# A change to a kernel

A Trainium2 kernel in raw Bass. Each change is traced through the code before it is run; then its result is given, and at the end why.

## The inputs

From the reference program:

~~~python
D_MODEL = 1024
BATCH = 1
SEQ = 512
DEPTH = 2
HEAD_DIM = 64
GM_GROUPS = 4
GM_CHUNK = 128
GM_WIDTH = GM_GROUPS * HEAD_DIM
DA_HEADS = 4
DA_QK_DIM = HEAD_DIM // 2
DA_V_DIM = HEAD_DIM
DA_QK_WIDTH = DA_HEADS * 2 * DA_QK_DIM
DA_WIDTH = DA_HEADS * DA_V_DIM
NSA_HEADS = 8
NSA_KV_GROUPS = 2
NSA_WIDTH = NSA_HEADS * HEAD_DIM
NSA_KV_WIDTH = NSA_KV_GROUPS * HEAD_DIM
CMP_LEN = 32
CMP_STRIDE = 16
CMP_HIDDEN = 256
SLC_LEN = 64
SLC_TOPK = 16
WIN = 512
FORCE_BONUS = 1000.0
Q_BLOCK = 128
SLC_Q_BLOCK = 64
D_FF = 2816
ROPE_THETA = 10000.0
EPS = 1e-6
N_MOD = 9
D_MIX = GM_WIDTH + DA_WIDTH + NSA_WIDTH
IN_WIDTHS = (GM_WIDTH, GM_WIDTH,
             DA_QK_WIDTH, DA_QK_WIDTH, DA_WIDTH,
             NSA_WIDTH, NSA_KV_WIDTH, NSA_KV_WIDTH, NSA_KV_WIDTH,
             NSA_KV_WIDTH, NSA_KV_WIDTH, NSA_KV_WIDTH, 3 * NSA_HEADS)
D_IN = 2 * GM_WIDTH + 2 * DA_QK_WIDTH + DA_WIDTH + NSA_WIDTH + 6 * NSA_KV_WIDTH + 3 * NSA_HEADS
DEPTH_2 = 1
D_MIX_2 = D_MODEL
def setup_inputs(seed=0):
    out = dict(first_inputs(seed))
    for name, value in second_inputs(seed + 1).items():
        if name != "x":
            out[name + "_2"] = value
    return out
def setup_inputs(seed=0):
    import zlib
    import numpy as np
    out = dict(_drawn_inputs(seed))
    spreads = {}
    factors = {'gm_ln_g': 5.217, 'da_lambda': 8.0, 'da_sub_g': 4.984, 'nsa_cmp_pe': 28.253}
    for name, (base, spread) in spreads.items():
        noise = np.random.default_rng([zlib.crc32(name.encode()), seed]).standard_normal(out[name].shape)
        drawn = base * np.exp(spread * noise) if base else spread * noise
        out[name] = __import__('jax').numpy.asarray(drawn.astype(out[name].dtype))
    for name, factor in factors.items():
        out[name] = (out[name] * factor).astype(out[name].dtype)
    return out
~~~

## The kernel

This version passes the check below. Parts that the changes do not touch are left out, as marked.

~~~python
import math
from contextlib import ExitStack
import numpy as np
import concourse.bass as bass
from concourse import mybir
F32 = mybir.dt.float32
U32 = mybir.dt.uint32
F32R = mybir.dt.float32r
BF16 = mybir.dt.bfloat16
ALU = mybir.AluOpType
ACT = mybir.ActivationFunctionType
X = mybir.AxisListType.X
P = 128
D = 1024
S = 512
L = 2
KD = D // P
TT = S // P
FF = 2816
KF = FF // P
HD = 64
# ... lines 22 to 27 left out
TOP = 16
PH = 8
NSEL = PH * TOP
C_IDENT, C_ONES, C_BLK, C_MASK, C_ROTD, C_ROTN = 0, 128, 256, 384, 512, 640
# ... lines 32 to 35 left out
P_BADA, P_NG, P_LNG, P_BS, P_SUBG, P_LAMV, P_PE, P_ALL = 0, 72, 96, 352, 608, 609, 737, 784
Q_CAW, Q_CAB, Q_NG, Q_NB, Q_PSC, Q_CCW, Q_L1G, Q_L1B, Q_FG, Q_ALL = 0, 62, 64, 66, 68, 70, 76, 84, 92, 112
GU, DQ, DK, NQ, KC, VC, KS, KW, NZ = 0, 2, 4, 6, 10, 12, 14, 15, 16
# ... lines 39 to 61 left out
def semaphores(nc, ctx, names, stage):
    sems = {}
    for n in names.split():
        n, _, many = n.partition("*")
        own = [ctx.enter_context(nc.semaphore(f"{stage}_{n}{k}" if many else f"{stage}_{n}")) for k in range(int(many or 1))]
        sems[n] = own if many else own[0]
    return sems
def zero(sp, sems):
    for own in sems.values():
        for s in own if isinstance(own, list) else [own]:
            sp.sem_clear(s)
class Handover:
    def __init__(self):
        self.before, self.now = None, None
    def take(self, nc, stage, names):
        ctx = ExitStack()
        self.now = (ctx, semaphores(nc, ctx, names, stage))
        return self.now[1]
    def zero_before(self, sp):
        if self.before is not None:
            zero(sp, self.before[1])
    def leave(self):
        if self.before is not None:
            self.before[0].close()
        self.before = self.now
def modulate(nc, T, link, n):
    c = slice(24 * n, 24 * n + 16)
    link(nc.vector.tensor_tensor(T.mod[:, c], T.raw[:, c], T.par[:, P_BADA + 24 * n:P_BADA + 24 * n + 16], ALU.add))
    link(nc.vector.scalar_tensor_tensor(T.gain[:, 8 * n:8 * n + 8], T.mod[:, 24 * n + 8:24 * n + 16], 1.0,
                                        T.par[:, P_NG + 8 * n:P_NG + 8 * n + 8], ALU.add, ALU.mult))
def modulate_gate(nc, T, link, n):
    c = slice(24 * n + 16, 24 * n + 24)
    link(nc.vector.tensor_tensor(T.mod[:, c], T.raw[:, c], T.par[:, P_BADA + 24 * n + 16:P_BADA + 24 * n + 24], ALU.add))
    if n != 1:
        link(nc.vector.tensor_scalar(T.mod[:, c], T.mod[:, c], 0.5, None, ALU.mult))
# ... lines 97 to 145 stand in the diff
            sp.dma_start(T.par[:, P_LNG:], T.d["par"][0][:, P_LNG:]).then_inc(M["lc_rest"], 16)
            sp.dma_start(T.q1[:, :], T.d["q1"]).then_inc(M["lc_rest"], 16)
            for n in (4, 5):
                sp.wait_ge(M["w_in"][n], 16)
            sp.wait_ge(M["lc_rest"], 32)
        @block.scalar
        def _(act):
            act.wait_ge(M["lc_col"], 16)
# ... lines 154 to 217 stand in the diff
                for j in range(TRIO):
                    nc.tensor.matmul(ps[:, j], T.whi[:, j, w], hh[:, k], start=k == 0, stop=False)
                    nc.tensor.matmul(ps[:, j], T.wlo[:, j, w], hh[:, k], start=False, stop=False)
# ... lines 221 to 241 stand in the diff
            link.add(nc.vector.memset(T.eps[:, 0:1], EPS))
            link.add(nc.vector.memset(T.eps[:, 1:2], LN_EPS))
# ... lines 244 to 282 stand in the diff
class Stream:
    def __init__(self, nc, T, M, first):
        self.nc, self.T, self.M, self.first = nc, T, M, first
    def ahead(self, sp=None, act=None, pool=None, pe=None):
        if sp is not None:
            for j in range(2):
                sp.sem_inc(self.M["w_in"][j], 32)
        if act is not None:
            act.sem_inc(self.M["w_hi"], 3)
        if pool is not None:
            pool.sem_inc(self.M["w_lo"], 5)
        if pe is not None:
            pe.sem_inc(self.M["w_mm"], 4)
    def load(self, sp, i, j):
        sp.wait_ge(self.M["w_lo"], i * 4 + j + 1)
        sp.dma_start(self.T.wraw[:, j % 2], self.T.d["wts"][self.first + i * 4 + j]).then_inc(self.M["w_in"][j % 2], 16)
    def landed(self, sp, n):
        sp.wait_ge(self.M["w_in"][n % 2], 16 * (n // 2) + 16)
    def round(self, act, i, j):
        act.wait_ge(self.M["w_in"][j % 2], i * 32 + 16 * (j // 2) + 16)
        act.wait_ge(self.M["w_mm"], i * 4 + j + 1)
        self.nc.scalar.activation(self.T.whi[:, j % 4], self.T.wraw[:, j % 2], ACT.Copy).then_inc(self.M["w_hi"], 1)
    def rest(self, pool, i, j):
        pool.wait_ge(self.M["w_hi"], i * 4 + j + 1)
        self.nc.gpsimd.tensor_tensor(self.T.wlo[:, j % 4], self.T.wraw[:, j % 2], self.T.whi[:, j % 4].bitcast(F32),
                                     ALU.subtract).then_inc(self.M["w_lo"], 1)
# ... lines 309 to 314 left out
    def slices(self, pe, i, j, out, xh, xl, k0, kt, first, last, x_split):
        pe.wait_ge(self.M["w_lo"], i * 4 + j + 3)
# ... lines 317 to 324 left out
    def pair(self, pe, out, xh, xl, x_hi, x_lo, n=0, done=0, order=range(KD)):
        pe.wait_ge(self.M["w_lo"], n + 4)
        for at, k in enumerate(order):
# ... lines 328 to 338 left out
def keep_busy(nc, T, pe, out, n, width=S):
    for _ in range(n):
        nc.tensor.matmul(out[:, 0:width], T.const[:, C_IDENT:C_IDENT + P], T.const[:, 0:width], start=True, stop=True,
                         skip_group_check=True)
HALVES = (slice(0, S // 2), slice(S // 2, S))
class Sums:
    def __init__(self, nc, T, M, acc, sq, ps):
        self.nc, self.T, self.M, self.acc, self.sq, self.ps = nc, T, M, acc, sq, ps
    def square(self, act, o, done):
        act.wait_ge(done, o + 1)
        if o >= 3:
            act.wait_ge(self.M["n_acc"], o - 2)
        out = self.acc if o == 0 else self.sq[:, o % 2]
        if o < KD - 1:
            self.nc.scalar.activation(out, self.T.xT[:, o], ACT.Square).then_inc(self.M["n_sq"], 1)
            return
        for a, t in enumerate(HALVES):
            act.wait_ge(done, o + 1 + a)
            self.nc.scalar.activation(out[:, t], self.T.xT[:, o, t], ACT.Square).then_inc(self.M["n_sq"], 1)
# ... lines 358 to 362 left out
    def total(self, pe, spare):
        pe.wait_ge(self.M["n_acc"], KD - 2)
        token_sums(self.nc, self.T, self.ps, self.acc, True, False)
        for a in range(2):
            pe.wait_ge(self.M["n_sq"], KD + a)
            mm = token_sums(self.nc, self.T, self.ps, self.sq[:, (KD - 1) % 2], False, a == 1, range(2 * a, 2 * a + 2))
        mm.then_inc(self.M["n_sum"], 1)
    def root(self, act):
        act.wait_ge(self.M["n_sum"], 1)
        self.nc.scalar.activation(self.T.root[:, :], self.ps[:, 0:TT], ACT.Sqrt, bias=self.T.eps[:, 0:1]).then_inc(self.M["n_root"], 1)
    def rstd(self, dve):
        dve.wait_ge(self.M["n_root"], 1)
        widen(self.nc, self.T, dve, self.M["n_rstd"])
    def spread(self, pe):
        spread(self.nc, self.T, pe, self.M["n_rstd"], self.T.psN)
def token_sums(nc, T, out, x, first, last, tiles=range(TT)):
    for t in tiles:
        mm = nc.tensor.matmul(out[:, t:t + 1], x[:, t * P:(t + 1) * P], T.const[:, C_ONES:C_ONES + 1],
                              start=first and t == 0, stop=last and t == TT - 1, skip_group_check=True)
    return mm
def widen(nc, T, dve, sem):
    nc.vector.reciprocal(T.inv[:, :], T.root[:, :]).then_inc(sem, 1)
    dve.wait_ge(sem, 1)
    wide = T.wide[:, :].rearrange("p (t m) -> p t m", t=TT)
    for a in range(2):
        nc.vector.tensor_copy(wide[:, 2 * a:2 * a + 2], T.inv[:, 2 * a:2 * a + 2].unsqueeze(2).to_broadcast([P, 2, P])
                              ).then_inc(sem, 1)
def spread(nc, T, pe, sem, out):
    for t in range(TT):
        pe.wait_ge(sem, t // 2 + 2)
        mm = nc.tensor.matmul(out[:, t * P:(t + 1) * P], T.wide[:, t * P:(t + 1) * P], T.const[:, C_IDENT:C_IDENT + P],
                              start=True, stop=True, skip_group_check=True)
    return mm
N_SEMS = "n_u n_hi n_lo "
def norm_split(nc, T, M, u, hi, lo, gain, shift, act=None, dve=None):
    slots = u.shape[1]
    for k in range(KD + 1):
        if act is not None and k < KD:
            act.wait_ge(M["n_u"], k + 1)
            nc.scalar.activation(hi[:, k], u[:, k % slots], ACT.Identity, bias=shift[:, k:k + 1]).then_inc(M["n_hi"], 1)
        if dve is not None:
            if k < KD:
                if slots == 2 and k >= 2:
                    dve.wait_ge(M["n_lo"], k - 1)
                nc.vector.scalar_tensor_tensor(u[:, k % slots], T.xT[:, k], gain[:, k:k + 1], T.psN[:, :],
                                               ALU.mult, ALU.mult).then_inc(M["n_u"], 1)
            if k:
                dve.wait_ge(M["n_hi"], k)
                nc.vector.scalar_tensor_tensor(lo[:, k - 1], u[:, (k - 1) % slots], shift[:, k - 1:k],
                                               hi[:, k - 1].bitcast(F32), ALU.add,
                                               ALU.subtract).then_inc(M["n_lo"], 1)
def split(nc, M, x, hi, lo, dve):
    for k in range(KD):
        dve.wait_ge(M["x_hi"], k + 1)
        nc.vector.tensor_tensor(lo[:, k], x[:, k], hi[:, k].bitcast(F32), ALU.subtract).then_inc(M["x_lo"], 1)
# ... lines 418 to 421 left out
def ffn(nc, T, layer, which):
    begun = layer == 0 and which == 0
    m = 2 * which
    shift, gain = T.mod[:, 24 * m:24 * m + 8], T.gain[:, 8 * m:8 * m + 8]
# ... lines 426 to 428 left out
    EARLY = 0 if which else 7
    ahead = which and layer + 1 < L
    col0, dots = (0, 16 * ahead) if which else (16 + 4 * EARLY, 56 - 4 * EARLY)
    mod_layer = layer + which
    split = ((3, 3, 3, 3, 2, 2, 0, 0) if ahead else (0,) * KD) if which else (4, 4, 4, 4, 4, 4, 4, 0)
    KL = 16
    with ExitStack() as ctx:
        sb = lambda n, s, t=F32: ctx.enter_context(nc.sbuf_tensor(n + T.tag + str(which), s, t))
        with ExitStack() as c2:
            wrow0 = c2.enter_context(nc.sbuf_tensor("m0_wrow" + T.tag + str(which), [P, 16, D], F32))
        ah = sb("f_ah", [P, KL, S], F32R)
        al = sb("f_al", [P, KL, S], F32R)
        with ExitStack() as c2:
            ahe = c2.enter_context(nc.sbuf_tensor("f_ahe" + T.tag + str(which), [P, KF - KL, S], F32R))
            ale = c2.enter_context(nc.sbuf_tensor("f_ale" + T.tag + str(which), [P, KF - KL, S], F32R))
        with ExitStack() as c2:
            erow = c2.enter_context(nc.sbuf_tensor("m_erow" + T.tag + str(which), [P, 2, 2, D], F32))
# ... lines 446 to 452 stand in the diff
        a32 = sb("f_a32", [P, 2, S])
        lt = sb("f_lt", [P, 16])
        some = sb("m_some", [P, 48])
        with ExitStack() as c2:
            hh = c2.enter_context(nc.sbuf_tensor("f_hh" + T.tag + str(which), [P, KD, S], F32R))
            hl = c2.enter_context(nc.sbuf_tensor("f_hl" + T.tag + str(which), [P, KD, S], F32R))
        wrow = sb("m_wrow", [P, 3, 2, D])
        prod = sb("m_prod", [P, D])
# ... lines 461 to 467 stand in the diff
        norm = (nc, T, M, sg, hh, hl, gain, shift)
        with nc.Block() as block:
            @block.sync
            def _(sp):
                T.sems.zero_before(sp)
                W.ahead(sp=sp)
                if begun:
                    for j in range(2):
                        sp.sem_inc(M["w_in"][j], 16)
                if EARLY:
                    def early(i, tiles):
                        for j in tiles:
                            W.load(sp, i, j)
                        for g in range(2):
                            sp.wait_ge(M["m_dot"], i * 4 + 2 * g - 1)
                            sp.dma_start(erow[:, g], T.d["ada"][mod_layer, i * 2 + 8 + g]).then_inc(M["m_early"][g], 16)
                    for g in range(2):
                        sp.dma_start(erow[:, g], T.d["ada"][mod_layer, 8 + g]).then_inc(M["m_early"][g], 16)
# ... lines 486 to 492 left out
                if ahead:
                    sp.dma_start(T.par[:, :], T.d["par"][layer + 1]).then_inc(M["f_par"], 16)
# ... lines 495 to 497 left out
                for o in range(KD):
                    while rows < dots // 2 and 2 * rows < sum(split[:o + 1]):
                        if rows < 3:
                            sp.wait_ge(M["w_mm"], UP + 4)
                        else:
                            sp.wait_ge(M["m_dot"], 4 * EARLY + 2 * (rows - 3) + 3)
                        sp.dma_start(wrow[:, rows % 3], T.d["ada"][mod_layer, col0 // 2 + rows]
                                     ).then_inc(M["m_row"][rows % 3], 16)
# ... lines 506 to 512 left out
            def _(pool):
                W.ahead(pool=pool)
                if begun:
                    pool.sem_inc(M["w_lo"], 1)
# ... lines 517 to 528 left out
            def _(act):
                W.ahead(act=act)
                if begun:
                    act.sem_inc(M["w_hi"], 1)
                else:
                    norm_split(*norm, act=act)
                def silu(i, g):
                    act.wait_ge(M["w_mm"], i * 4 + 2 * g + 5)
                    act.wait_ge(M["f_prod"], i * 2 + g + 1)
                    nc.scalar.activation(sg[:, g], ps[:, 2 * g], ACT.Silu).then_inc(M["f_silu"], 1)
# ... lines 539 to 589 left out
                dve.sem_inc(M["m_dot"], 1)
# ... lines 591 to 657 left out
def proj_mix(nc, T, layer):
    with ExitStack() as ctx:
        M = T.sems.take(nc, "proj_mix", N_SEMS + S_SEMS + "p_rope p_wt p_hi p_lo p_tmm p_tout z_act z_dve "
                                "r_w r_rot r_t1 r_rope r_ch r_var r_root r_tri r_vn r_gelu r_sq r_sg r_y r_sig "
                                "c_w1 c_pe c_zero c_mm1 c_silu c_turn c_hid c_mm2 c_k c_rot")
        sb = lambda n, s, t=F32: ctx.enter_context(nc.sbuf_tensor(n + T.tag, s, t))
        hh = sb("p_hh", [P, KD, S], F32R)
        hl = sb("p_hl", [P, KD, S], F32R)
# ... lines 666 to 686 left out
        psG = ctx.enter_context(nc.psum_tensor("c_psG" + T.tag, [P, S], F32))
        psK = T.psN[:, :].rearrange("p (n c) -> p n c", n=4)
        hidden, turned = psG[:, 0:256], psG[:, 256:512].rearrange("p (a k n) -> p a k n", a=2, k=2)
        act_rows = T.z[:, VC, 256:512]
        chunks = ((0, 512), (512, NTOK - 512))
        shift = T.mod[:, 24:32]
# ... lines 693 to 699 left out
        with nc.Block() as block:
# ... lines 701 to 721 left out
            def _(pool):
                W.ahead(pool=pool)
                def blocks(kv):
                    made = 8 * kv
                    for g in range(2):
                        pool.wait_ge(M["z_dve"], 2 * kv + g + 1)
                        src = T.z[:, (KC, VC)[kv] + g, :].rearrange("p (c l two) -> p l c two", two=2, l=8)
# ... lines 729 to 756 left out
            def _(act):
# ... lines 758 to 771 left out
                for s in range(ROPE0 + 1, PROJ_T + 1):
                    z = Z_ORDER[s - 1]
                    act.wait_ge(M["w_mm"], s + 4)
                    if z >= DQ:
                        scale = 32 ** -0.5 if DQ <= z < DK else 64 ** -0.5 if NQ <= z < NQ + 4 else 1.0
# ... lines 777 to 979 left out
def soft_attention(nc, T):
# ... lines 981 to 985 left out
    SLOTS, LAG = 4, 3
# ... lines 987 to 1000 left out
    with ExitStack() as ctx:
        M = T.sems.take(nc, "soft_attention", "a_s a_nm a_e a_rc a_pr a_ch a_t a_te a_td a_pv a_o "
                                "a_cs a_cm a_ce a_cp a_ct a_cte a_gate b_sq b_sum b_mean b_root b_wide b_mm b_y")
# ... lines 1004 to 1013 left out
        sq = sb("a_sq", [P, 2, S])
        root = sb("a_root", [P, 16])
        rstd = sb("a_rstd", [P, 16])
# ... lines 1017 to 1019 left out
        wide = sb("a_wide", [P, 16, HD])
# ... lines 1021 to 1027 left out
        with nc.Block() as block:
# ... lines 1029 to 1032 left out
            def _(pe):
# ... lines 1034 to 1062 left out
                def values(v):
# ... lines 1064 to 1071 left out
                    for k in range(i + 1):
                        for b in range(1 if da else 2):
                            for r in range(2):
                                c = TD + t * P + 64 * r if da else (TVS, TVW)[b] + 64 * r
                                prob = PT[:, v % 2, r, 0, k] if da else PT[:, v % 2, b, r, k]
                                mm = nc.tensor.matmul(psO[64 * r:64 * r + 64, i * P:(i + 1) * P],
# ... lines 1078 to 1080 left out
                                                      skip_group_check=True)
                    if not da and closes:
                        pe.wait_ge(M["a_cte"], t + 1)
                        mm = nc.tensor.matmul(psO[:, :], T.vcmp[:, :], ctp[:, :], start=False, stop=True,
                                              skip_group_check=True)
# ... lines 1086 to 1209 left out
                def weights(g):
                    da, t, i, s = place(g)
                    q = g % SLOTS
                    dve.wait_ge(M["a_e"], 2 * g + 2)
                    if da:
                        n = P * (i + 1)
                        first = 8 * t + 2 * i + s
                        link(nc.vector.reciprocal(rc[:, q, 1:2], sm[:, q, 1:2]))
                        link(nc.vector.tensor_scalar(rc[:, q, 1:2], rc[:, q, 1:2], nlam[:, 0:1],
                                                     den[:, first:first + 1], ALU.mult, ALU.mult))
                        nc.vector.scalar_tensor_tensor(pb[:, q, 0, 0:n], pb[:, q, 1, 0:n], rc[:, q, 1:2],
                                                       pb[:, q, 0, 0:n], ALU.mult, ALU.add).then_inc(M["a_pr"], 1)
                    else:
                        nc.vector.reciprocal(rc[:, q], sm[:, q]).then_inc(M["a_rc"], 1)
# ... lines 1224 to 1302 left out
        M = T.sems.take(nc, "out_proj", S_SEMS + Q_SEMS + "x_hi x_lo o_res o_pre")
# ... lines 1304 to 1306 left out
        sq = ctx.enter_context(nc.sbuf_tensor("o_sq" + T.tag, [P, 2, S], F32))
        pre = ctx.enter_context(nc.sbuf_tensor("o_pre" + T.tag, [P, 16], F32))
        W = Stream(nc, T, M, at)
        ps = ctx.enter_context(nc.psum_tensor("o_ps" + T.tag, [P, 4, S], F32))
# ... lines 1311 to 1369 left out
def second_mix(nc, T):
# ... lines 1371 to 1373 left out
    PADA, PADP, PADC = 32, 16, 2
# ... lines 1375 to 1377 left out
    scale = HD ** -0.5
# ... lines 1379 to 1389 left out
        M = T.sems.take(nc, "second_mix", S_SEMS + "x_f x_hi x_lo p_wt v_tmm z_act z_dve "
                                "v_w v_pad v_diag v_ch v_conv v_dmm v_dc v_win v_pool v_mu v_cen v_sq v_var v_root v_rcp "
                                "v_nrm v_sc v_y k_c k_s k_sig k_scan k_w k_t k_te k_pv k_o "
                                "o_first o_piv o_low o_res n_acc n_sqa l_part l_mu l_msb l_cen l_cp l_sq l_sum l_var l_pre l_root n_rstd")
# ... lines 1394 to 1400 left out
        sg = sb("m_sg", [P, 2, S])
        chs = sb("m_chs", [P, 2, S])
        stay = sb("k_stay", [P, 2, sum(widths)])
        take = sb("k_take", [P, 2, sum(widths)])
# ... lines 1405 to 1412 left out
        first = sb("v_first", [P, 2, 16])
# ... lines 1414 to 1419 left out
        psD = T.psN
# ... lines 1421 to 1431 left out
        def bank(name):
            return psZ[:, uses.index(name) % 2]
# ... lines 1434 to 1466 left out
                def turn(un):
                    hd, t, r, i, cols = place(un)
                    pe.wait_ge(M["k_w"], un + 1)
                    if un >= 2:
                        pe.wait_ge(M["k_te"], un - 1)
                    for k in range(i + 1):
                        mm = nc.tensor.transpose(psT[:, un % 2, k * P:(k + 1) * P],
                                                 take[:, hd % 2, starts[i] + k * P:starts[i] + (k + 1) * P], ident)
                    mm.then_inc(M["k_t"], 1)
# ... lines 1476 to 1603 left out
                def high(k):
                    nc.scalar.activation(xh[:, k], y[:, k], ACT.Copy).then_inc(M["x_hi"], 1)
# ... lines 1606 to 1714 left out
                def low(k, n):
                    dve.wait_ge(M["x_hi"], KD + n + 1)
                    nc.vector.tensor_tensor(xl[:, k], y[:, k], xh[:, k].bitcast(F32), ALU.subtract).then_inc(M["x_lo"], 1)
# ... lines 1718 to 1862 left out
def flat(tile, row, size, at=0):
    whole = tile[:, :, :].rearrange("p m k -> p (m k)")
    at = row * tile.shape[-1] + at
# ... lines 1866 to 1955 left out
        src = self.T.d["wts"][self.first + n].rearrange("p (a b) -> p a b", a=self.raw(n).shape[1])
# ... lines 1957 to 1970 left out
    def rest(self, pool, n):
        pool.wait_ge(self.M["w_hi"], n + 1)
        hi = self.T.whi[:, self.at(n)].rearrange("p (a b) -> p a b", a=self.raw(n).shape[1])
        lo = self.T.wlo[:, self.at(n)].rearrange("p (a b) -> p a b", a=self.raw(n).shape[1])
        self.nc.gpsimd.tensor_tensor(lo, self.raw(n), hi.bitcast(F32), ALU.subtract).then_inc(self.M["w_lo"], 1)
# ... lines 1976 to 1982 left out
def peer(nc, T):
# ... lines 1984 to 1999 left out
    with ExitStack() as ctx:
        M = T.sems.take(nc, "peer", S_SEMS + f"w_ahead*5 x_t x_n x_hi x_lo e_keys e_q e_q0 e_s0 e_s1 e_sc e_sv e_top e_ch e_x e_xo x_c x_cp g_uv*{LOW + TOPS + OWN + SPARE} "
                                "g_dot g_gelu g_w g_diag g_mm g_ln g_wide g_lnp g_al g_ch g_st g_cp g_rt g_fin g_out g_end h_dif h_exp h_pick h_some")
# ... lines 2003 to 2005 left out
        dot, wgt, diag, aid = T.dot, T.wgt, T.diag, T.aid
        rest, st, mv = T.rest, T.st, T.mv
# ... lines 2008 to 2017 left out
        EARLY = len(early)
# ... lines 2019 to 2036 left out
        with nc.Block() as block:
# ... lines 2038 to 2089 left out
            def _(pe):
# ... lines 2091 to 2106 left out
                def turn(n):
                    t, half = divmod(n, 2)
                    pe.wait_ge(M["x_n"], 4 * half + 4)
                    if n >= 2:
                        pe.wait_ge(M["e_xo"], n - 1)
                    for k in range(4):
                        mm = nc.tensor.transpose(psX[:, half, k * P:(k + 1) * P],
                                                 T.xT[:, 4 * half + k, t * P:(t + 1) * P], ident)
                    mm.then_inc(M["e_x"], 1)
# ... lines 2116 to 2119 left out
                def widen(a):
                    pe.wait_ge(M["g_ln"], 16)
                    pe.wait_ge(M["e_q"], NQ2)
                    if a:
                        pe.wait_ge(M["e_sv"], NQ2)
                        pe.wait_ge(M["e_top"], NQ2)
                    for k in range(4):
                        one = T.const[0:8, C_IDENT + 4 * a + k:C_IDENT + 4 * a + k + 1].to_broadcast([8, P])
                        mm = nc.tensor.matmul((psQ, psS)[a][:, k // 2, k % 2 * 256:k % 2 * 256 + 256], one, lnrow, start=True,
                                              stop=True)
                    mm.then_inc(M["g_wide"], 1)
# ... lines 2131 to 2177 left out
                def group(t, n):
                    for k in range(TOP):
                        j = LOOP0 * TOP + k
                        pe.wait_ge(M["g_uv"][slot_of[j]], n * 16 + 16 * (turn_of[j] + 1 - LOOP0))
                        pe.wait_ge(M["g_diag"], n * TOP + k + 1)
                        for c in range(2):
                            mm = nc.tensor.matmul(banks[t % 2][c], diag[:, (LOOPS + k // FOUR) % 4, k % FOUR],
                                                  slots[slot_of[j]][:, D + c * S:D + (c + 1) * S], start=False,
                                                  stop=k == TOP - 1, skip_group_check=True)
                        mm.then_inc(M["g_mm"], 1)
# ... lines 2188 to 2200 left out
            def _(act):
# ... lines 2202 to 2213 left out
                def turned(n):
# ... lines 2215 to 2220 left out
                def weights(s):
                    j0, size = sets[s]
                    act.wait_ge(M["g_dot"], j0 + size)
                    nc.scalar.activation(dot[:, s % 4, 0:size], dot[:, s % 4, 0:size],
                                         ACT.Gelu_apprx_tanh).then_inc(M["g_gelu"], 1)
                    act.wait_ge(M["g_gelu"], s + 1)
                    act.wait_ge(M["h_pick"], j0 // TOP + 1)
                    for k in range(size):
                        at = j0 % TOP + k
                        nc.scalar.activation(wgt[:, s % 4, k:k + 1], dot[:, s % 4, k:k + 1], ACT.Copy,
                                             scale=T.gates[:, j0 // TOP, at:at + 1]).then_inc(M["g_w"], 1)
                    act.wait_ge(M["g_w"], j0 + size)
                    if s >= 4:
                        act.wait_ge(M["g_mm"], sum(sets[s - 4]))
                    for k in range(size):
                        nc.scalar.activation(diag[:, s % 4, k], ident, ACT.Copy,
                                             scale=wgt[:, s % 4, k:k + 1]).then_inc(M["g_diag"], 1)
                for k in range(KD):
                    act.wait_ge(M["x_t"], k + 1)
                    nc.scalar.activation(T.xT[:, k], tmp[:, k % 2], ACT.Identity,
                                         scale=T.q1[:, Q_L1G + k:Q_L1G + k + 1],
                                         bias=T.q1[:, Q_L1B + k:Q_L1B + k + 1]).then_inc(M["x_n"], 1)
# ... lines 2243 to 2310 left out
            def _(dve):
# ... lines 2312 to 2332 left out
                def kept(u):
                    src, tv, ti = rest[:, 1], B["best"], B["pos"]
# ... lines 2335 to 2342 left out
                def dots(s):
                    j0, size = sets[s]
                    if j0 == 0:
                        dve.wait_ge(M["e_xo"], 2)
                    if j0 == PH * TOP:
                        dve.wait_ge(M["e_xo"], 2 * TT)
                    if s >= 4:
                        dve.wait_ge(M["g_w"], sum(sets[s - 4]))
                    for k in range(size):
                        j = j0 + k
                        u = slots[slot_of[j]][:, 0:D]
                        landed(dve, j)
                        nc.vector.tensor_tensor_reduce(u, u, xtok[:, j // (PH * TOP)], 1.0, 0.0, ALU.mult, ALU.add,
                                                       dot[:, s % 4, k:k + 1]).then_inc(M["g_dot"], 1)
# ... lines 2357 to 2458 left out
                def group(n, t, keeps=True, picks=True):
                    if picks:
                        half(n + 2, "best")
                        half(n + 2, "pick")
                    for q in range(TOP // FOUR):
                        four(n, q, t)
                        if q < 2 and keeps:
                            kept(2 * n - 2 * LOOP0 + q)
# ... lines 2467 to 2483 left out
def build(nc, d):
    T = Tensors()
    T.d = d
    T.sems = Handover()
    with ExitStack() as ctx:
        sb = lambda n, s: ctx.enter_context(nc.sbuf_tensor(n, s, F32))
        T.const = sb("const", [P, C_ALL])
        T.xT = sb("xT", [P, KD, S])
        T.q1 = sb("q1", [P, Q_ALL])
        T.eps = sb("eps", [P, 16])
        T.zero = sb("zero", [P, P])
        with ExitStack() as cw:
# ... lines 2496 to 2498 left out
            T.rstd = cw.enter_context(nc.sbuf_tensor("rstd", [P, S], F32))
            T.wide = T.rstd
            T.root, T.inv = T.eps[:, 4:8], T.eps[:, 8:12]
            T.psN = ctx.enter_context(nc.psum_tensor("psN", [P, S], F32))
# ... lines 2503 to 2537 left out
        T.low = sb("g_low", [P, 5, 2 * D])
        sb("g_hold", [P, 2 * S + TT * D + 4096 + SLOTS_OWN * 2 * D + 2048 + 2048 + 1024 + 3072 + 256 + 128 + small])
        T.top = sb("g_top", [P, 4, 2 * D])
# ... lines 2541 to 2544 left out
        T.crow = s1("crow", [P, D])
        T.par = s1("par", [P, P_ALL])
        T.mod = s1("mod", [P, 80])
        T.gain = s1("gain", [P, 32])
        T.raw = s1("raw", [P, 112])
        T.lam = s1("lam", [P, 16])
        T.ccol = s1("ccol", [P, 64])[:, 0:KD]
# ... lines 2552 to 2571 left out
def constants():
# ... lines 2573 to 2581 left out
    for at, cos, sin, half in ((C_ROTD, C_COSD, C_SIND, 16), (C_ROTN, C_COSN, C_SINN, 32)):
# ... lines 2583 to 2586 left out
        low = p % (2 * half) < half
# ... lines 2588 to 2601 left out
            win = np.where(p < 64, (2, 8)[a], (4, 16)[a])
            c[:, C_INVC + 16 * a + t] = 1.0 / np.minimum(t + 1, win)
    c[:, C_IOTA:C_IOTA + 16] = np.arange(16)[None]
    c[:, C_SCALE:C_SCALE + NZ] = 1.0
    c[:, C_SCALE + DQ:C_SCALE + DQ + 2] = 32 ** -0.5
    c[:, C_SCALE + NQ:C_SCALE + NQ + 4] = 64 ** -0.5
    return c, rope
def tiles(w, cols):
    k, n = w.shape[0] // P, len(cols) // P
    return w[:, cols].reshape(k, P, n, P).transpose(2, 1, 0, 3).reshape(n, P, k * P)
def columns(v):
    return v.reshape(-1, P).T
def layouts(i):
    a = {}
    c = np.ascontiguousarray
    a["const"], a["rope"] = constants()
    a["xT"] = c(i["x"][0].T.reshape(KD, P, S).transpose(1, 0, 2))
# ... lines 2619 to 2625 stand in the diff
        for n in range(3):
            par[l, :, P_NG + 8 * n:P_NG + 8 * n + 8] = columns(i["norm_g"][l, n])
        par[l, :, P_LNG:P_LNG + 256] = i["gm_ln_g"][l][None]
        par[l, :, P_BS:P_BS + 256] = np.repeat(i["gm_b_s"][l].reshape(2, 2, P), 64, axis=1).transpose(1, 0, 2).reshape(P, 256)
        par[l, :, P_SUBG] = np.tile(i["da_sub_g"][l], 2)
        par[l, :, P_LAMV:P_LAMV + 128] = i["da_lambda"][l].reshape(1, 128)
        par[l, :, P_PE:P_PE + 32] = i["nsa_cmp_pe"][l].reshape(2, 16, 2, HD).transpose(2, 3, 0, 1).reshape(P, 32)
    a["par"] = par
    r = np.arange
    o = 1280
    q = [np.concatenate([r(o + 64 * t, o + 64 * t + 64), r(o + 64 * (t + 4), o + 64 * (t + 4) + 64)]) for t in range(4)]
    dup = lambda s: np.concatenate([r(s, s + 64)] * 2 + [r(s + 64, s + 128)] * 2)
    zc = np.concatenate([r(0, 256), r(512, 768), r(768, 1024)] + q + [dup(1792), dup(1920), r(2048, 2176), r(2304, 2432)])
    tc = np.concatenate([r(256, 512), r(1024, 1280), r(2176, 2304), r(2432, 2560), r(2560, 2584)])
    a["wtok"] = c(i["w_in"][:, :, tc].reshape(L, KD, P, NTOK).transpose(0, 2, 1, 3))
    a["ws"] = c(i["gm_w_s"].transpose(0, 3, 1, 2))
    a["w1"] = c(i["nsa_cmp_w1"].reshape(L, 32, P, 256).transpose(0, 2, 1, 3))
# ... lines 2643 to 2656 left out
                stream.append(tiles(i["w_in"][l], zc)[list(Z_ORDER)])
# ... lines 2658 to 2671 left out
    for at, n in ((Q_CAB, "conv_a_b_2"), (Q_NG, "norm_a_g_2"), (Q_NB, "norm_a_b_2"), (Q_PSC, "pool_scale_2"),
                  (Q_L1G, "ln1_g_2"), (Q_L1B, "ln1_b_2")):
# ... lines 2674 to 2695 left out
~~~

## The check

Each version is built for the chip and then run in the instruction-level simulator with its race detector on. The run must end, and the outputs must be finite and agree with the reference within bounds. A version can fail by a data race, a semaphore race, a deadlock, NaN or inf, wrong values, a read of memory that it has not written, or a refusal by the build. The simulator fills memory that was never written with NaN and refuses most reads of bytes that still belong to an earlier tile.

## Change 1, to the kernel above

~~~diff
--- before.py
+++ after.py
@@ -97,49 +97,51 @@
 def mod_dot(nc, T, dve, M, row, prod, out, d):
     dve.wait_ge(M["m_dot"], d + 1)
     nc.vector.tensor_tensor_reduce(prod, row, T.crow[:, :], 1.0, 0.0, ALU.mult, ALU.add, out).then_inc(M["m_dot"], 1)
-ON_PE = 6
 TRIO = 3
-def first_products(nc, T, wrow, own, hh, hl, u, prod, ps, psD):
-    third, fourth, sq, xr = own
-    SLOTS = xr.shape[1]
-    M = T.sems.take(nc, "first", "lc_c lc_col lc_silu lc_const lc_x*2 lc_par lc_rest m_row*16 m_dot m_ch m_pre m_pd m_sg m_bg "
-                            "n_sq n_sum n_root n_rstd n_xr n_v n_hi n_lo w_in*6 w_hi w_lo")
+GROUP = 4
+def first_products(nc, T, wrow, own, hh, hl, u, prod, ps, psD, psE):
+    third, fourth, sq, line = own
+    M = T.sems.take(nc, "first", "lc_c lc_col lc_silu lc_const lc_x*2 lc_par lc_rest m_wide*8 m_row*8 m_dot m_ch m_bg m_line m_flat "
+                            "m_turn m_shift n_sq n_sum n_root n_rstd n_u n_hi n_lo w_in*6 w_hi w_lo")
     raws = [T.wraw[:, 0], T.wraw[:, 1], third[:, :], fourth[:, :]]
     shift, gain, above = T.mod[:, 0:8], T.gain[:, 0:8], T.mod[:, 8:16]
-    scale_at = lambda k: KD + k
-    bank = lambda b: (psD[:, 0], psD[:, 1], ps[:, TRIO])[b % 3]
-    dot_order = [scale_at(0), scale_at(1), 6, 7] + [scale_at(k) for k in range(2, KD)]
+    wide = [wrow[:, 4 * g:4 * g + 4].rearrange("p a d -> p (a d)").rearrange("p (c n) -> p c n", c=KD) for g in range(2)]
+    turned = (ps[:, TRIO], psD[:, 0])
+    root = T.rstd
     with nc.Block() as block:
         @block.sync
         def _(sp):
-            def row(b):
-                src = T.d["adap"][b] if b < ON_PE else T.d["ada"][0, b // 2][:, b % 2]
-                sp.dma_start(wrow[:, b], src).then_inc(M["m_row"][b], 16)
+            def group(g, q):
+                sp.dma_start(wide[g][:, 2 * q:2 * q + 2], T.d["adaw"][g, :, 2 * q:2 * q + 2]).then_inc(M["m_wide"][4 * g + q], 16)
+            def row(k):
+                sp.dma_start(wrow[:, 8 + k], T.d["ada"][0, 4 + k // 2][:, k % 2]).then_inc(M["m_row"][k], 16)
             def weights(n):
                 sp.dma_start(raws[n], T.d["wts"][n]).then_inc(M["w_in"][n], 16)
             def x(a):
                 sp.dma_start(T.xT[:, 4 * a:4 * a + 4], T.d["xT"][:, 4 * a:4 * a + 4]).then_inc(M["lc_x"][a], 16)
             sp.dma_start(T.ccol[:, :], T.d["ccol"]).then_inc(M["lc_col"], 16)
+            for q in range(2):
+                group(0, q)
             sp.dma_start(T.crow[:, :], T.d["c"]).then_inc(M["lc_c"], 16)
-            row(scale_at(0))
-            row(scale_at(1))
+            sp.dma_start(T.const[:, :], T.d["const"]).then_inc(M["lc_const"], 16)
             x(0)
+            for q in range(2, 4):
+                group(0, q)
+            row(0)
+            x(1)
+            sp.dma_start(T.par[:, 0:P_LNG], T.d["par"][0][:, 0:P_LNG]).then_inc(M["lc_par"], 16)
+            row(1)
+            for n in range(TRIO):
+                weights(n)
+            row(2)
+            row(3)
+            for q in range(4):
+                group(1, q)
+            row(4)
+            row(5)
+            weights(3)
             row(6)
-            sp.dma_start(T.const[:, :], T.d["const"]).then_inc(M["lc_const"], 16)
-            sp.dma_start(T.par[:, 0:P_LNG], T.d["par"][0][:, 0:P_LNG]).then_inc(M["lc_par"], 16)
-            x(1)
-            row(0)
-            weights(0)
             row(7)
-            weights(1)
-            row(1)
-            weights(2)
-            for k in range(2, KD):
-                row(scale_at(k))
-                if k < ON_PE:
-                    row(k)
-                if k == 4:
-                    weights(3)
             for n in (4, 5):
                 sp.wait_ge(M["w_lo"], n - 3)
                 sp.dma_start(T.wraw[:, n - 4], T.d["wts"][n]).then_inc(M["w_in"][n], 16)
@@ -154,64 +156,62 @@
             nc.scalar.activation(T.ccol[:, :], T.ccol[:, :], ACT.Silu).then_inc(M["lc_silu"], 1)
             act.wait_ge(M["lc_c"], 16)
             nc.scalar.activation(T.crow[:, :], T.crow[:, :], ACT.Silu).then_inc(M["lc_silu"], 1)
-            act.wait_ge(M["m_ch"], 3)
-            nc.scalar.activation(T.eps[:, 12:13], T.eps[:, 0:1], ACT.Sqrt).then_inc(M["m_pre"], 1)
-            for k in range(KD):
+            def square(k):
                 act.wait_ge(M["lc_x"][k // 4], 16)
                 if k >= 2:
                     act.wait_ge(M["n_sum"], k - 1)
                 nc.scalar.activation(sq[:, k % 2], T.xT[:, k], ACT.Square).then_inc(M["n_sq"], 1)
-            act.wait_ge(M["n_sum"], KD)
-            nc.scalar.activation(T.root[:, :], T.psN[:, 0:TT], ACT.Sqrt, bias=T.eps[:, 0:1]).then_inc(M["n_root"], 1)
+            def flat_line(g):
+                act.wait_ge(M["m_line"], g + 1)
+                nc.scalar.activation(line[0:1, g], psD[0:1, g], ACT.Copy).then_inc(M["m_flat"], 1)
             def round_weights(n):
                 act.wait_ge(M["w_in"][n], 16)
                 nc.scalar.activation(T.whi[:, n], raws[n], ACT.Copy).then_inc(M["w_hi"], 1)
+            def high(k):
+                act.wait_ge(M["m_shift"], k // GROUP + 1)
+                act.wait_ge(M["n_u"], k + 1)
+                nc.scalar.activation(hh[:, k], u[:, k % 2], ACT.Identity, bias=shift[:, k:k + 1]).then_inc(M["n_hi"], 1)
+            for k in range(4):
+                square(k)
+            flat_line(0)
+            for k in range(4, KD):
+                square(k)
+            act.wait_ge(M["n_sum"], KD)
+            act.wait_ge(M["m_ch"], 3)
+            nc.scalar.activation(root[:, :], T.psN[:, :], ACT.Sqrt, bias=T.eps[:, 0:1]).then_inc(M["n_root"], 1)
             for n in range(TRIO):
                 round_weights(n)
-            act.wait_ge(M["lc_par"], 16)
-            act.wait_ge(M["m_bg"], 1)
-            for k in range(KD):
-                if k == 5:
-                    round_weights(3)
-                if k < ON_PE:
-                    act.wait_ge(M["m_pd"], k + 1)
-                    found = bank(k)[:, k:k + 1]
-                else:
-                    act.wait_ge(M["m_dot"], dot_order.index(k) + 2)
-                    found = T.raw[:, k:k + 1]
-                nc.scalar.activation(shift[:, k:k + 1], found, ACT.Identity,
-                                     bias=T.par[:, P_BADA + k:P_BADA + k + 1]).then_inc(M["m_sg"], 1)
-                at = scale_at(k)
-                act.wait_ge(M["m_dot"], dot_order.index(at) + 2)
-                nc.scalar.activation(gain[:, k:k + 1], T.raw[:, at:at + 1], ACT.Identity,
-                                     scale=T.par[:, P_NG + k:P_NG + k + 1], bias=above[:, k:k + 1]).then_inc(M["m_sg"], 1)
-                act.wait_ge(M["m_sg"], 2 * k + 2)
-                act.wait_ge(M["n_xr"], k + 1)
-                nc.scalar.activation(hh[:, k], xr[:, k % SLOTS], ACT.Identity, scale=gain[:, k:k + 1],
-                                     bias=shift[:, k:k + 1]).then_inc(M["n_hi"], 1)
+            for k in range(4):
+                high(k)
+            flat_line(1)
+            high(4)
+            high(5)
+            round_weights(3)
+            high(6)
+            high(7)
         @block.gpsimd
         def _(pool):
-            def rest(n):
+            for n in range(TRIO + 1):
                 pool.wait_ge(M["w_hi"], n + 1)
                 nc.gpsimd.tensor_tensor(T.wlo[:, n], raws[n], T.whi[:, n].bitcast(F32), ALU.subtract).then_inc(M["w_lo"], 1)
-            for n in range(TRIO):
-                rest(n)
-            for k in range(KD):
-                pool.wait_ge(M["n_hi"], k + 1)
-                pool.wait_ge(M["n_v"], k + 1)
-                nc.gpsimd.tensor_tensor(hl[:, k], u[:, k % 2], hh[:, k].bitcast(F32), ALU.subtract).then_inc(M["n_lo"], 1)
-                if k == 5:
-                    rest(3)
         @block.tensor
         def _(pe):
-            def found(b):
-                pe.wait_ge(M["m_row"][b], 16)
-                if b >= 3:
-                    pe.wait_ge(M["m_sg"], 2 * (b - 3) + 1)
-                for c in range(KD):
-                    mm = nc.tensor.matmul(bank(b)[:, b:b + 1], wrow[:, b, c * P:(c + 1) * P], T.ccol[:, c:c + 1],
-                                          start=c == 0, stop=c == KD - 1, skip_group_check=True)
-                mm.then_inc(M["m_pd"], 1)
+            def dots(g, q):
+                pe.wait_ge(M["m_wide"][4 * g + q], 16)
+                for c in (2 * q, 2 * q + 1):
+                    mm = nc.tensor.matmul(psD[0:1, g], T.ccol[:, c:c + 1], wide[g][:, c], start=c == 0, stop=c == KD - 1)
+                if q == 3:
+                    mm.then_inc(M["m_line"], 1)
+            def turn(g):
+                pe.wait_ge(M["m_flat"], g + 1)
+                for k in range(GROUP):
+                    mm = nc.tensor.matmul(turned[g][:, k:k + 1], line[0:1, g, k * P:(k + 1) * P], T.const[0:1, C_IDENT:C_IDENT + 1],
+                                          start=True, stop=True, skip_group_check=True)
+                mm.then_inc(M["m_turn"], 1)
+            def total(k):
+                pe.wait_ge(M["n_sq"], k + 1)
+                nc.tensor.matmul(T.psN[:, :], T.const[:, C_ONES:C_ONES + P], sq[:, k % 2], start=k == 0,
+                                 stop=k == KD - 1).then_inc(M["n_sum"], 1)
             def trio(k):
                 w = slice(k * P, (k + 1) * P)
                 pe.wait_ge(M["n_hi"], k + 1)
@@ -221,21 +221,29 @@
                 pe.wait_ge(M["n_lo"], k + 1)
                 for j in range(TRIO):
                     nc.tensor.matmul(ps[:, j], T.whi[:, j, w], hl[:, k], start=False, stop=k == KD - 1)
+            pe.wait_ge(M["lc_silu"], 1)
+            for q in range(2):
+                dots(0, q)
             pe.wait_ge(M["lc_const"], 16)
-            keep_busy(nc, T, pe, psD[:, 1], 4)
-            for k in range(KD):
-                pe.wait_ge(M["n_sq"], k + 1)
-                token_sums(nc, T, T.psN, sq[:, k % 2], k == 0, k == KD - 1).then_inc(M["n_sum"], 1)
-                keep_busy(nc, T, pe, psD[:, 1], 1, 256)
-            pe.wait_ge(M["lc_silu"], 1)
-            found(0)
-            spread(nc, T, pe, M["n_rstd"], T.psN).then_inc(M["n_rstd"], 1)
-            found(1)
+            for k in range(4):
+                total(k)
+            for q in range(2, 4):
+                dots(0, q)
+            keep_busy(nc, T, pe, psE, 2)
+            turn(0)
+            keep_busy(nc, T, pe, psE, 2)
+            for k in range(4, KD):
+                total(k)
+            keep_busy(nc, T, pe, psE, 8)
             pe.wait_ge(M["w_lo"], TRIO)
             for k in range(KD):
-                if k + 2 < ON_PE:
-                    found(k + 2)
-                trio(k)
+                if k < 4:
+                    trio(k)
+                    dots(1, k)
+                else:
+                    if k == 4:
+                        turn(1)
+                    trio(k)
         @block.vector
         def _(dve):
             link = Chain(dve, M["m_ch"])
@@ -244,39 +252,48 @@
             link(nc.vector.memset(T.zero[:, :], 0.0))
             dve.wait_ge(M["lc_silu"], 2)
             dve.sem_inc(M["m_dot"], 1)
-            def dot(d):
-                b = dot_order[d]
-                dve.wait_ge(M["m_row"][b], 16)
-                mod_dot(nc, T, dve, M, wrow[:, b], prod, T.raw[:, b:b + 1], d)
+            def dot(k):
+                dve.wait_ge(M["m_row"][k], 16)
+                mod_dot(nc, T, dve, M, wrow[:, 8 + k], prod, T.raw[:, KD + k:KD + k + 1], k)
+            def moved(g):
+                c = slice(GROUP * g, GROUP * g + GROUP)
+                dve.wait_ge(M["m_turn"], g + 1)
+                nc.vector.tensor_tensor(shift[:, c], turned[g][:, 0:GROUP], T.par[:, P_BADA + GROUP * g:P_BADA + GROUP * g + GROUP],
+                                        ALU.add).then_inc(M["m_shift"], 1)
             def scaled(k):
-                if k >= SLOTS:
-                    dve.wait_ge(M["n_hi"], k - SLOTS + 1)
-                    dve.wait_ge(M["n_v"], k - SLOTS + 1)
-                nc.vector.tensor_tensor(xr[:, k % SLOTS], T.xT[:, k], T.psN[:, :], ALU.mult).then_inc(M["n_xr"], 1)
-            def moved(k):
-                dve.wait_ge(M["m_sg"], 2 * k + 2)
-                dve.wait_ge(M["n_xr"], k + 1)
+                dve.wait_ge(M["m_dot"], k + 2)
+                link(nc.vector.scalar_tensor_tensor(gain[:, k:k + 1], T.raw[:, KD + k:KD + k + 1], T.par[:, P_NG + k:P_NG + k + 1],
+                                                    above[:, k:k + 1], ALU.mult, ALU.add))
                 if k >= 2:
                     dve.wait_ge(M["n_lo"], k - 1)
-                nc.vector.tensor_scalar(u[:, k % 2], xr[:, k % SLOTS], gain[:, k:k + 1], shift[:, k:k + 1], ALU.mult,
-                                        ALU.add).then_inc(M["n_v"], 1)
-            for d in range(3):
-                dot(d)
+                nc.vector.scalar_tensor_tensor(u[:, k % 2], T.xT[:, k], gain[:, k:k + 1], root[:, :], ALU.mult,
+                                               ALU.mult).then_inc(M["n_u"], 1)
+            def low(k):
+                dve.wait_ge(M["n_hi"], k + 1)
+                nc.vector.scalar_tensor_tensor(hl[:, k], u[:, k % 2], shift[:, k:k + 1], hh[:, k].bitcast(F32), ALU.add,
+                                               ALU.subtract).then_inc(M["n_lo"], 1)
+            dot(0)
             dve.wait_ge(M["lc_par"], 16)
             nc.vector.scalar_tensor_tensor(above, T.par[:, P_BADA + 8:P_BADA + 16], 1.0, T.par[:, P_NG:P_NG + 8], ALU.add,
                                            ALU.mult).then_inc(M["m_bg"], 1)
+            dve.wait_ge(M["m_bg"], 1)
+            moved(0)
+            dot(1)
             dve.wait_ge(M["n_root"], 1)
-            widen(nc, T, dve, M["n_rstd"])
-            dot(3)
-            dve.wait_ge(M["n_rstd"], 4)
-            for k in range(2):
+            nc.vector.reciprocal(root[:, :], root[:, :]).then_inc(M["n_rstd"], 1)
+            dve.wait_ge(M["n_rstd"], 1)
+            scaled(0)
+            scaled(1)
+            low(0)
+            for k in range(2, KD):
+                dot(k)
+                if k == GROUP:
+                    low(k - 1)
+                    moved(1)
                 scaled(k)
-            for k in range(2, KD):
-                moved(k - 2)
-                scaled(k)
-                dot(k + 2)
-            moved(KD - 2)
-            moved(KD - 1)
+                if k != GROUP:
+                    low(k - 1)
+            low(KD - 1)
     T.sems.leave()
 S_SEMS = "w_in*2 w_hi w_lo w_mm "
 Q_SEMS = "n_sq n_acc n_sum n_root n_rstd "
@@ -446,7 +463,9 @@
             eprod = c2.enter_context(nc.sbuf_tensor("m_eprod" + T.tag + str(which), [P, D], F32))
         with ExitStack() as c2:
             own = [c2.enter_context(nc.sbuf_tensor("m0_" + n + T.tag + str(which), s, F32))
-                   for n, s in (("third", [P, D]), ("fourth", [P, D]), ("sq", [P, 2, S]), ("xr", [P, 6, S]))]
+                   for n, s in (("third", [P, D]), ("fourth", [P, D]), ("sq", [P, 2, S]), ("line", [P, 2, S]))]
+        with ExitStack() as c2:
+            psE = c2.enter_context(nc.psum_tensor("m0_psE" + T.tag + str(which), [P, S], F32))
         c3 = ctx.enter_context(ExitStack())
         c3.enter_context(nc.sbuf_tensor("f_hold" + T.tag + str(which), [P, 2 * (KF - KL), S], F32R))
         sg = sb("f_sg", [P, 2, S])
@@ -461,7 +480,7 @@
         ps = ctx.enter_context(nc.psum_tensor("f_ps" + T.tag + str(which), [P, 4, S], F32))
         psD = ctx.enter_context(nc.psum_tensor("f_psD" + T.tag + str(which), [P, 2, S], F32))
         if begun:
-            first_products(nc, T, wrow0, own, hh, hl, sg, a32[:, :, :].rearrange("p a t -> p (a t)"), ps, psD)
+            first_products(nc, T, wrow0, own, hh, hl, sg, a32[:, :, :].rearrange("p a t -> p (a t)"), ps, psD, psE)
         M = T.sems.take(nc, f"ffn{which}", FFN_SEMS)
         W = Stream(nc, T, M, layer * LAYER_T + (FFN_T + PROJ_T + OUT_T if which else 0))
         Q = Sums(nc, T, M, a32[:, 0], sg, T.psN)
@@ -2619,7 +2638,7 @@
     a["c"] = c(np.broadcast_to(i["c"], (P, D)))
     a["ada"] = c(i["w_ada"].transpose(0, 2, 1).reshape(L, 36, 2, P, D).transpose(0, 1, 3, 2, 4))
     a["ccol"] = c(columns(i["c"]))
-    a["adap"] = c(i["w_ada"][0][:, 0:ON_PE * P].reshape(KD, P, ON_PE, P).transpose(2, 1, 0, 3).reshape(ON_PE, P, D))
+    a["adaw"] = c(i["w_ada"][0][:, 0:D].reshape(KD, P, 2, S).transpose(2, 1, 0, 3))
     par = np.zeros((L, P, P_ALL), np.float32)
     for l in range(L):
         par[l, :, P_BADA:P_BADA + 72] = columns(i["b_ada"][l])
~~~

### Trace

1. The hunks in order.
 - `first_products`: `ON_PE`, `xr`, `m_pd`, `m_sg`, `n_xr`, `n_v` go. `line`, `psE`, `m_wide*8`, `m_row*8`, `m_line`, `m_flat`, `m_turn`, `m_shift`, `n_u` come.
 - Sync: two wide groups into `wrow` slots 0..7, eight rows into 8..15, new DMA order.
 - ACT: squares, `flat_line`, a full-width Sqrt into `T.rstd`, `high`.
 - Pool: only the four weight remainders.
 - PE: `dots`, `turn`, `total`, `keep_busy` on `psE`.
 - DVE: `dot`, `moved`, `scaled`, `low`, with the reciprocal in place.
 - `ffn`: `xr` [P,6,S] becomes `line` [P,2,S]; `psE` is taken and released before `ps`/`psD`.
 - `layouts`: `adap` becomes `adaw`.

2. Layout. `adaw` reshapes [1024,1024] to [c,p,g,n] = (8,128,2,512) and transposes to [g,p,c,n]. The DMA source `[g, :, 2*q:2*q+2]` is [128,2,512]. `wide[g]` is 4 slots of 1024 viewed as 8 x 512, so its slice has the same shape. For q=3, g=1 it ends at byte 32 KiB, slot 7; rows start at slot 8 and end at 15 of 16. Row k reads `ada[0, 4 + k//2][:, k%2]`, block 2*(4+k//2)+k%2 = 8+k, the scale block. It lands in `raw[:, 8+k]`, which `scaled(k)` reads. Indices agree.

3. Mathematics of shift. `dots` gives psD[0,g,n] = sum over c,p of ccol[p,c]*w[cP+p, 512g+n], K=128, M=1, N=512, one bank. `turn(g)` multiplies line[0:1, g, kP:(k+1)P] (K=1, M=128) by the [1,1] identity corner, putting element 512g+128k+m at partition m, column k. `moved(g)` adds bias column 4g+k into mod column 4g+k. For g=1,k=3 that is column 7. Gain is raw*norm_g + (b+1)*norm_g, as before. All right in value.

4. Norm. `total(k)` uses the 128 columns from `C_ONES` (128 to 256, exactly up to `C_BLK`) as the stationary operand. The passing `token_sums` uses only the first of those columns; the fill lies in left-out lines. If the block is uniform, every partition gets the token mean. Sqrt with eps and the reciprocal then give rstd over [P,S]. `scaled` forms x*gain*rstd; `high` adds shift; `low` subtracts the rounded value. The same split as `norm_split`.

5. Does anyone overwrite `T.rstd`? `widen` wrote the same buffer through `T.wide`, and here it is no longer called. ACT writes it, DVE waits `n_root` 1, reciprocates, waits `n_rstd` 1, then reads. Closed.

6. Does eps exist before Sqrt? ACT waits `m_ch` 3, the same count the old eps read took. `scaled` adds further links on `m_ch`, which only raise it. Closed.

7. First half by hand. PE: `lc_silu` 1 (ccol's activation is the first of two on in-order ACT), dots(0,0..1), `lc_const`, total 0..3. ACT squares 0..3, where square 3 needs `n_sum` 2, supplied by total(1). dots(0,3) raises `m_line` to 1; ACT copies the line and `m_flat` is 1; turn(0) runs; `m_turn` 1. Then squares 4..7 and totals 4..7 alternate: square 4 needs `n_sum` 3, already 4. Nothing circular.

8. DVE and ACT after that. dot(0) waits `m_dot` 1 from `sem_inc`. moved(0) makes `m_shift` 1. scaled(0) waits `m_dot` 2, scaled(1) waits 3, both dots done. ACT high(0) needs `m_shift` 1, `n_u` 1. low(0) waits `n_hi` 1. For k=2: scaled(2) waits `n_lo` 1, low(1) waits `n_hi` 2. At k=7: scaled(7) waits `n_lo` 6, given by low(5) at k=6; then low(6), low(7).

9. Can the middle deadlock at k=4? PE must finish trio(3), which needs `n_lo` 4, before dots(1,3) and turn(1). DVE runs low(3) ahead of moved(1), and low(3) waits `n_hi` 4, which ACT posts before `flat_line(1)`. So `n_lo` reaches 4, trio(3) and dots(1,3) run, `m_line` 2, `m_flat` 2, turn(1), `m_turn` 2, moved(1), `m_shift` 2, high(4). The early `low(k - 1)` at GROUP is what breaks the cycle. scaled(4) needs `n_lo` 3, held.

10. Slots of `u`. scaled(4) rewrites slot 0, last read by high(2) and low(2); `n_lo` 3 covers both, as low(2) itself waited `n_hi` 3. scaled(5) waits `n_lo` 4 for slot 1. `sq` slot k%2 is covered by `n_sum` k-1. Ordered.

11. PSUM banks. `psN` is live. ACT reads psD[0:1,0] after `m_line` 1, while PE writes `psE` and then stops at `m_flat`. turn(0) writes ps[:,3], which DVE alone reads; PE does not write it again here. dots(1) goes to psD[:,1]; turn(1) writes psD[:,0], whose ACT read ended before `m_flat` 1. DVE reads that while PE waits for `n_hi` 5, before it goes on with ps[:,0..2]. No shared bank. `start=True` on each of turn's four columns clears bits, not data, as the Trainium skill's PSUM page states, so earlier columns survive.

12. Where does `psE` lie? It is released before `ps`, so its bytes overlap a bank taken later; stack placement after `psN` puts it on ps[:,0]. All `keep_busy` writes are on PE and precede trio(0), whose `start=k == 0` overwrites the whole bank. The same skill page has matmuls landing in issue order. If the overlap were ps[:,3], the eight late calls would clobber turned[0]; `ps` would need to grow downward for that, and nothing printed suggests it. With upward placement it closes, needing 7 banks at peak.

13. SBUF. The `own` group falls from 24 KiB to 4+4+4+4 = 16 KiB, inside the 24 KiB of `f_hold`, so `sg` and later live buffers stay clear. `line` partition 0 is written by ACT before PE reads it (`m_flat`).

14. Operands. `moved` has one PSUM input on DVE; Pool touches SBUF only; hl is written by DVE in F32R as in `norm_split`. In `first_products` raw[:,6:8] lose a writer, but raw[:,0:6] had none there before, so no whole-range reader can exist before a later stage writes them. Final `w_hi` 4, `w_lo` 4 match what ffn's extra increments assume.

15. Weighing. No wait lacks its increment, the new semaphores have single producers in order, and values agree. The riskiest new access is `psE` over a bank of `ps`, closed by PE order and the start of trio(0). The forecast is that the version passes.

Verdict before the run: it passes the check (chance of passing: 83 in 100).

### Result

The version passed the check. It also gave the right result on a Trainium2 chip.

## Why change 1 passed

A near version deadlocked:

~~~text
DeadlockException: Deadlock detected!
simulate(): machine quiescent with 46 timeline(s) still parked — deadlock:
  core 0 I-136: parked on SemWait { wait: SyncWait { sync_type: semaphore, id: 127, ant_name: Some("first_m_line"), wait_mode: sem_ge_imm, wait_value: Some(2), wait_reg: None }, receive_overhead_ns: 8 }
  core 0 I-163: parked on SemWait { wait: SyncWait { sync_type: semaphore, id: 144, ant_name: Some("first_w_hi"), wait_mode: sem_ge_imm, wait_value: Some(4), wait_reg: None }, receive_overhead_ns: 35 }
[cut]
~~~

From that version to this one:

~~~diff
--- before.py
+++ after.py
@@ -107,5 +107,5 @@
     shift, gain, above = T.mod[:, 0:8], T.gain[:, 0:8], T.mod[:, 8:16]
     wide = [wrow[:, 4 * g:4 * g + 4].rearrange("p a d -> p (a d)").rearrange("p (c n) -> p c n", c=KD) for g in range(2)]
-    turned = (ps[:, TRIO], psE[:, :])
+    turned = (ps[:, TRIO], psD[:, 0])
     root = T.rstd
     with nc.Block() as block:
@@ -182,8 +182,7 @@
             for n in range(TRIO):
                 round_weights(n)
-            for k in range(3):
+            for k in range(4):
                 high(k)
             flat_line(1)
-            high(3)
             high(4)
             high(5)
@@ -289,8 +288,10 @@
             for k in range(2, KD):
                 dot(k)
-                if k == 4:
+                if k == GROUP:
+                    low(k - 1)
                     moved(1)
                 scaled(k)
-                low(k - 1)
+                if k != GROUP:
+                    low(k - 1)
             low(KD - 1)
     T.sems.leave()
~~~

The version does not deadlock because both ACT and DVE finish slice 3 before they block on the second shift group.

PE queues `trio(3)`, then `dots(1, 3)`, then `turn(1)`. `trio(3)` needs `n_hi` 4 and `n_lo` 4. `dots(1, 3)` posts `m_line` 2.

ACT runs `high(3)` as the last trip of `for k in range(4)`, ahead of `flat_line(1)`. In the near version `flat_line(1)` stood before `high(3)`. ACT waited for `m_line` 2, PE waited in `trio(3)` for `n_hi` 4, and that increment sat behind ACT's wait. The printed part of the message shows ACT's side, and PE's wait follows from the code: I-136 is parked on `first_m_line` 2, the wait in `flat_line(1)`. I-163 waits for `first_w_hi` 4, which `round_weights(3)` posts further down ACT's list. It is a consequence.

DVE had a second cycle there. `moved(1)` waits `m_turn` 2, and `low(3)`, the source of `n_lo` 4, came after it. Now `if k == GROUP:` issues `low(k - 1)` first. Repairing only the ACT order was not run; by the code it would still stop.

The deciding rule comes from the code, backed by the Trainium skill's PSUM page on strict FIFO queues: an instruction that feeds a wait's producer must not be queued behind that wait.

The trace in hindsight. The forecast was right. Step 9 decided it: it placed `high(3)` before `flat_line(1)` and `low(3)` before `moved(1)`, and followed both to `m_shift` 2. The near run confirms the ACT half; the DVE half alone was not run. Step 12 guessed the placement of `psE`, and step 4 took the fill of the `C_ONES` block as uniform from left-out lines. The passing check gives correct values with both in place, though it does not show the bank `psE` took. The chip run also gave the right result.

To carry over. When a staged handover between engines is threaded into a per-slice loop, list for each blocking wait the slices its producer must finish first, and check on every engine involved that those slices are issued before the wait.
